# A change to a kernel

A Trainium2 kernel in raw Bass. Each change is traced through the code before it is run; then its result is given, and at the end why.

## The inputs

From the reference program:

~~~python
D_MODEL = 1024
BATCH = 1
SEQ = 256
DEPTH = 1
EPS = 1e-6
CHUNK = 128
SSD_INNER = D_MODEL
SSD_HEADDIM = 64
SSD_HEADS = SSD_INNER // SSD_HEADDIM
SSD_GROUPS = 2
SSD_STATE = 128
SSD_CONV = 4
SSD_CONV_DIM = SSD_INNER + 2 * SSD_GROUPS * SSD_STATE
LRU_WIDTH = D_MODEL
LRU_BLOCKS = 4
LRU_BLOCK = LRU_WIDTH // LRU_BLOCKS
LRU_CONV = 4
LRU_C = 8.0
RET_HEADS = 4
RET_QK_DIM = D_MODEL // (2 * RET_HEADS)
RET_V_DIM = D_MODEL // RET_HEADS
RET_WIDTH = RET_HEADS * RET_V_DIM
ROPE_BASE = 10000.0
FFN_DIM = 3 * D_MODEL
FFN_CONV = 3
N_BRANCHES = 3
IN_SPLITS = (SSD_INNER, SSD_CONV_DIM, SSD_HEADS, LRU_WIDTH, LRU_WIDTH,
             RET_HEADS * RET_QK_DIM, RET_HEADS * RET_QK_DIM, RET_WIDTH, RET_WIDTH,
             N_BRANCHES * D_MODEL)
IN_PROJ_DIM = sum(IN_SPLITS)
DEPTH_2 = 2
CTX_LEN = 256
GRID_W = 64
CONV_W = D_MODEL // 4
CONV_K = 31
MLSTM_DH = 64
MLSTM_W = D_MODEL // 4
MLSTM_HEADS = MLSTM_W // MLSTM_DH
MLSTM_CHUNK = 64
DIFF_DH = 64
Q_BLOCK = 128
def setup_inputs(seed=0):
    out = dict(first_inputs(seed))
    for name, value in second_inputs(seed + 1).items():
        if name != "x":
            out[name + "_2"] = value
    return out
def setup_inputs(seed=0):
    import zlib
    import numpy as np
    out = dict(_drawn_inputs(seed))
    spreads = {}
    factors = {'ssd_conv_b': 3.247,
     'ssd_norm': 4.365,
     'lru_b_a': 8.0,
     'lru_b_i': 8.0,
     'norm_ffn': 3.254,
     'ffn_conv_b': 4.229,
     'norm1_g_2': 5.349,
     'norm2_g_2': 4.538,
     'conv_b_2': 7.593,
     'conv_ln_g_2': 8.0,
     'conv_ln_b_2': 8.0,
     'mlstm_norm_g_2': 8.0,
     'diff_norm_g_2': 7.104,
     'final_g_2': 2.966}
    for name, (base, spread) in spreads.items():
        noise = np.random.default_rng([zlib.crc32(name.encode()), seed]).standard_normal(out[name].shape)
        drawn = base * np.exp(spread * noise) if base else spread * noise
        out[name] = jnp.asarray(drawn.astype(out[name].dtype))
    for name, factor in factors.items():
        out[name] = (out[name] * factor).astype(out[name].dtype)
    return out
~~~

## The kernel

This version passes the check below. Parts that the changes do not touch are left out, as marked.

~~~python
import math
from contextlib import ExitStack
import numpy as np
import concourse.bass as bass
from concourse import mybir
F32 = mybir.dt.float32
F32R = mybir.dt.float32r
U32 = mybir.dt.uint32
ALU = mybir.AluOpType
ACT = mybir.ActivationFunctionType
AX = mybir.AxisListType
P = 128
D = 1024
KT = D // P
T = 256
TT = T // P
# ... lines 17 to 24 left out
ML_H, ML_D = 4, 64
DF_H = 4
CONV_K = 31
PEER_H, TOPK, NK = 8, 16, 128
LAYERS = 2
def small_columns():
    cols = {}
    at = 0
# ... lines 33 to 46 left out
SMALL, N_SMALL = small_columns()
def const_columns():
    cols = {}
    at = 0
# ... lines 51 to 111 left out
        self.tensor, self.size, self.at = tensor, size, 0
    def take(self, *shape):
        n = int(np.prod(shape))
        assert self.at + n <= self.size, (self.at, n, self.size)
        ap = self.tensor[:, self.at:self.at + n]
        self.at += n
        if len(shape) == 2:
            return ap.rearrange("p (a b) -> p a b", b=shape[1])
        if len(shape) == 3:
            return ap.rearrange("p (a b c) -> p a b c", b=shape[1], c=shape[2])
        return ap
def linker(eng, sem):
    n = [0]
    def link(ins):
        n[0] += 1
        ins.then_inc(sem, 1)
        eng.wait_ge(sem, n[0])
    return link
def build(nc, x, smalls, consts, mix_tables, tables, axial, w_in1, w_lru, w_br, w_o1, w_f1, w_f2, ada, w_in2,
          w_out2, w_q2, keys2, peer_u, peer_v, lam, out):
    ctx = ExitStack()
    with ctx:
        def sb(name, shape):
            return ctx.enter_context(nc.sbuf_tensor(name, shape, F32))
        def pair_of(name, shape):
            at = (nc.sbuf_base + 31) // 32 * 32
            return sb(name, shape), nc.alloc_sbuf_tensor_at(name + "_r", shape, F32R, offset=at)
        CS = sb("CS", [P, N_CONST])
        SM = sb("SM", [P, N_SMALL])
        ones = sb("ones", [P, P])
        eps = sb("eps", [P, 8])
        MODS = sb("MODS", [P, LAYERS, 48, 2])
# ... lines 144 to 146 left out
        X = sb("X", [P, KT, 2, T])
        H, H_r = pair_of("H", [P, KT, 2, T])
        n_arena = 36600
        cond = H[:, 2, 0, :].rearrange("p (a b) -> p a b", b=32)
        arena_at = (nc.sbuf_base + 31) // 32 * 32
        arena = sb("arena", [P, n_arena])
        bank = [ctx.enter_context(nc.psum_tensor(f"bank{i}", [P, 512], F32)) for i in range(8)]
# ... lines 154 to 158 left out
        def sm(name):
            o, n = SMALL[name]
            return SM[:, o:o + n]
# ... lines 162 to 164 left out
        ident = cc("ident")
# ... lines 166 to 208 left out
        def col(n, kt, width=P):
# ... lines 210 to 220 left out
        def low(eng, n0, m, a_hi, lows, pre=0):
# ... lines 222 to 263 left out
        class Phase:
            def __init__(self, *names):
                self.names = names
            def __enter__(self):
                self.sems = [nc.alloc_semaphore(n) for n in self.names]
                self.block = nc.Block()
                return (self.block.__enter__(), *self.sems)
            def __exit__(self, *e):
                self.block.__exit__(*e)
                for s in self.sems:
                    nc.gpsimd.sem_clear(s)
                    nc.release_semaphore(s)
# ... lines 276 to 279 left out
        def rms_phase(jobs, parts=None):
            n0 = used[0]
            with Phase("squares", "sums", "roots", "v_chain", "normed", "highs", "first_hi", "first_lo") as (
# ... lines 283 to 321 left out
                def _(dve):
# ... lines 323 to 326 left out
                    for j, (src, dst, gain, shift) in enumerate(jobs):
# ... lines 328 to 332 left out
                        if parts is not None:
                            for kt in range(KT):
                                dve.wait_ge(highs, KT * j + kt + 1)
# ... lines 336 to 341 left out
        A = Space(arena, n_arena)
        with Phase("loaded") as (block, loaded):
            @block.sync
            def _(sp):
                sp.dma_start(X[:, :, 1, :], x[:, :, 1, :]).then_inc(loaded, 16)
# ... lines 347 to 391 left out
        with Phase("tables_in", "by_act", "by_dve", "a_chain", "v_chain", "dt_soft", "a_hi", "p_lo") as (
                block, tables_in, by_act, by_dve, a_chain, v_chain, dt_soft, a_hi, p_lo):
            sems = {"act": by_act, "dve": by_dve}
            @block.sync
            def _(sp):
                for i in range(4):
                    stream(sp, 24 + 4 * i)
                    k = slice(2 * i, 2 * i + 2)
                    sp.dma_start(X[:, k, 0, :], x[:, k, 0, :]).then_inc(tables_in, 16)
# ... lines 401 to 424 left out
            def _(dve):
# ... lines 426 to 428 left out
                dve.tensor_scalar(dtT, bank[0][0:SSD_H, 0:T], sm("dt_bias")[0:SSD_H], None, ALU.add).then_inc(by_dve, 1)
                for b in range(1, 21):
                    _, dst, i = kinds[b]
                    w, bias, nb = (("ssd_conv_w", "ssd_conv_b", 12) if dst is xbc else ("lru_conv_w", "lru_conv_b", 8))
# ... lines 433 to 441 left out
                    ins.then_inc(by_dve, 1)
# ... lines 443 to 447 left out
            def _(act):
                link = linker(act, a_chain)
                for b in range(85):
                    f, dst, i = kinds[b]
                    if b == 5:
                        act.wait_ge(by_dve, 1)
# ... lines 454 to 456 left out
                    if b == 10:
                        act.activation(acsT, acsT, ACT.Ln, bias=1.0).then_inc(dt_soft, 1)
                    if b == 37:
                        for c in range(12):
                            act.wait_ge(by_dve, c + 2)
# ... lines 462 to 468 left out
        A.at = mixer_mark
# ... lines 470 to 477 left out
        with Phase("v_pad", "a_cond", "small_t", "xs_t", "cb_ps", "bc_ps", "y_ps", "yt_ps", "v_small", "v_xs", "v_cb", "v_seg",
# ... lines 479 to 535 left out
            def _(act):
                act.wait_ge(v_pad, 1)
                act.activation(cond[:, :, 0:2], sm("cond").rearrange("p (a b) -> p a b", b=2), ACT.Silu).then_inc(a_cond, 1)
# ... lines 539 to 544 left out
                for t in range(TT):
                    for c in range(2):
                        act.activation(y_tok[:, t, c * 512:(c + 1) * 512], bank[2 * t + c][:, :],
                                       ACT.Copy).then_inc(a_ytok, 1)
# ... lines 549 to 593 left out
        A.at = mixer_mark
        rms_phase([(lambda kt: xbc[:, kt, :], lambda kt: xbc[:, kt, :], column("ssd_norm"), None)])
        A.at = mixer_mark
# ... lines 597 to 600 left out
        with Phase("v_c", "a_lam", "v_r", "a_r", "a_sp", "v_sp", "gates_ps", "a_gates", "a_exp", "v_u2",
# ... lines 602 to 632 left out
            def _(act):
# ... lines 634 to 637 left out
                act.activation(sp_l[:, 0, :], sp_l[:, 0, :], ACT.Ln, bias=1.0).then_inc(a_sp, 1)
                for o in range(LRU_O):
# ... lines 640 to 643 left out
                    act.activation(r_g[:, o, :], bank[o % 4][:, 0:T], ACT.Sigmoid,
                                   bias=sm("lru_b_a")[:, o:o + 1]).then_inc(a_gates, 1)
                    act.activation(i_g[:, o, :], bank[o % 4][:, T:2 * T], ACT.Sigmoid,
                                   bias=sm("lru_b_i")[:, o:o + 1]).then_inc(a_gates, 1)
                act.wait_ge(v_sp, 1)
                act.wait_ge(a_gates, 16)
                for o in range(LRU_O):
                    act.activation(u_t[:, o, :], r_g[:, o, :], ACT.Tanh, scale=sp_l[:, 1, o:o + 1]).then_inc(a_r, 1)
                act.wait_ge(a_r, 8)
                for o in range(LRU_O):
                    act.activation(r_g[:, o, :], r_g[:, o, :], ACT.Exp, scale=sp_l[:, 2, o:o + 1]).then_inc(a_exp, 1)
                for o in range(LRU_O):
                    act.wait_ge(v_u2, o + 1)
                    act.activation(u_t[:, o, :], u_t[:, o, :], ACT.Sqrt).then_inc(a_sqrt, 1)
# ... lines 658 to 690 left out
        A.at = mixer_mark
# ... lines 692 to 699 left out
        with Phase("rot_ps", "v_rot", "rotated", "vt_ps", "a_vt", "sc_ps", "v_sc", "y_ps", "a_y", "a_sq", "norm_ps",
# ... lines 701 to 754 left out
            def _(act):
                for b in range(8):
                    act.wait_ge(vt_ps, b + 1)
                    act.activation(v_tok[:, :, b * P:(b + 1) * P],
                                   bank[2 + b % 2][:, 0:T].rearrange("p (t c) -> p t c", t=TT), ACT.Copy).then_inc(a_vt, 1)
                for h in range(RET_H):
                    act.wait_ge(y_ps, h + 1)
                    act.activation(y_ret[:, 2 * h:2 * h + 2, :],
                                   bank[h % 2][:, :].rearrange("p (t c) -> p t c", t=2), ACT.Copy).then_inc(a_y, 1)
# ... lines 764 to 766 left out
                    act.activation(ysq[:, h % 2, :, :], y_ret[:, 2 * h:2 * h + 2, :], ACT.Square).then_inc(a_sq, 1)
                for h in range(RET_H):
                    act.wait_ge(v_inv, h + 1)
                    act.activation(rs_r[:, h, :], rs_r[:, h, :], ACT.Sqrt).then_inc(a_root, 1)
            @block.vector
            def _(dve):
# ... lines 773 to 791 left out
                for h in range(RET_H):
                    dve.wait_ge(norm_ps, h + 1)
                    link(dve.tensor_scalar(rs_r[:, h, :], bank[4 + h % 2][:, 0:T], 1.0 / T, EPS, ALU.mult, ALU.add))
                    dve.reciprocal(rs_r[:, h, :], rs_r[:, h, :]).then_inc(v_inv, 1)
# ... lines 796 to 805 left out
        with Phase("by_dve", "v_chain") as (block, by_dve, v_chain):
# ... lines 807 to 812 left out
            def _(pe):
                for b in range(24):
                    evac_wait(pe, {"dve": by_dve}, ["dve"] * 24, b, 4)
                    product(pe, n0 + b, bank[b % 4][:, 0:T], lambda kt: branches[b // 8][:, kt, :])
            @block.vector
            def _(dve):
                link = linker(dve, v_chain)
                for b in range(24):
                    br, d = 2 - b // 8, b % 8
                    dve.wait_ge(blocks_done, n0 + b + 1)
                    if b < 8:
                        dve.tensor_tensor(merged[:, d, :], bank[b % 4][:, 0:T], gates[:, br * 8 + d, :],
                                          ALU.mult).then_inc(by_dve, 1)
                    else:
                        dve.tensor_tensor(tm, bank[b % 4][:, 0:T], gates[:, br * 8 + d, :], ALU.mult).then_inc(by_dve, 1)
                        dve.wait_ge(by_dve, b + 1)
                        link(dve.tensor_tensor(merged[:, d, :], merged[:, d, :], tm, ALU.add))
        used[0] += 24
        def residual(n, rhs, gain=None, streams=(1,), kgroups=1):
# ... lines 832 to 834 left out
            with Phase("by_dve") as (block, by_dve):
# ... lines 836 to 839 left out
                def _(pe):
                    for d in range(n):
                        if d >= 4:
                            pe.wait_ge(by_dve, (d - 3) * len(streams))
                        for g in range(kgroups):
                            arrived(pe, n0 + d * kgroups + g)
                            for kt in range(KT):
                                mm = pe.matmul(bank[d % 4][:, 0:width], col(n0 + d * kgroups + g, kt),
                                               rhs(g * KT + kt), start=(g == 0 and kt == 0),
                                               stop=(g == kgroups - 1 and kt == KT - 1))
                            mm.then_inc(blocks_done, 1)
                @block.vector
                def _(dve):
                    for d in range(n):
                        dve.wait_ge(blocks_done, n0 + (d + 1) * kgroups)
                        for j, s in enumerate(streams):
                            ps = bank[d % 4][:, j * T:(j + 1) * T]
                            if gain is None:
                                dve.tensor_tensor(X[:, d, s, :], X[:, d, s, :], ps, ALU.add).then_inc(by_dve, 1)
                            else:
                                dve.scalar_tensor_tensor(X[:, d, s, :], ps, gain(d, s), X[:, d, s, :], ALU.mult,
                                                         ALU.add).then_inc(by_dve, 1)
            used[0] += n * kgroups
        def lambda_init(l):
            return 0.8 - 0.6 * math.exp(-0.3 * l)
        def lambda_of(l):
            return eps[:, 1 + l:2 + l]
# ... lines 867 to 872 stand in the diff
        A.take(FFN_T, T)
        n0 = used[0]
        with Phase("v_conv", "a_gelu", "by_dve", "v_chain", "a_hi", "p_lo", "a_fhi") as (
                block, v_conv, a_gelu, by_dve, v_chain, a_hi, p_lo, a_fhi):
            @block.sync
            def _(sp):
                stream(sp, 48)
            @block.tensor
            def _(pe):
                for b in range(48):
                    if b >= 6:
                        pe.wait_ge(by_dve if b % 2 else v_conv, (b - 6) // 2 + 1)
                    product3(pe, n0, b, p_lo, bank[b % 6][:, 0:T], h_hi, h_lo)
            @block.gpsimd
            def _(pool):
                for b in range(NH, 49):
                    low(pool, n0, b, a_hi, p_lo, pre=NH)
            @block.scalar
            def _(act):
                def keep_high(i):
                    act.wait_ge(by_dve, i + 1)
                    act.activation(f_hi[:, i, :], f[:, i, :], ACT.Copy).then_inc(a_fhi, 1)
                for i in range(FFN_T):
                    if 2 * i + 3 < 49:
                        high(act, n0, 2 * i + 3, a_hi)
# ... lines 898 to 901 left out
                    if 2 * i + 4 < 49:
                        high(act, n0, 2 * i + 4, a_hi)
# ... lines 904 to 906 left out
            def _(dve):
                link = linker(dve, v_chain)
                def up(i):
                    dve.wait_ge(a_gelu, i + 1)
                    dve.wait_ge(blocks_done, n0 + 2 * i + 2)
                    dve.tensor_tensor(f[:, i, :], f[:, i, :], bank[(2 * i + 1) % 6][:, 0:T], ALU.mult).then_inc(by_dve, 1)
                def keep_low(i):
                    dve.wait_ge(a_fhi, i + 1)
                    dve.tensor_tensor(f_lo[:, i, :], f[:, i, :], f_hi[:, i, :].bitcast(F32), ALU.subtract)
                for i in range(FFN_T):
                    y, ps = f[:, i, :], bank[2 * i % 6]
                    w = sm("ffn_conv_w")
                    dve.wait_ge(blocks_done, n0 + 2 * i + 1)
                    link(dve.tensor_scalar(y, ps[:, 0:T], w[:, 48 + i:49 + i], sm("ffn_conv_b")[:, i:i + 1],
# ... lines 921 to 927 left out
                    if 2 <= i < FFN_T - 1:
                        keep_low(i - 2)
                up(FFN_T - 1)
                for i in range(FFN_T - 3, FFN_T):
                    keep_low(i)
# ... lines 933 to 940 stand in the diff
                    sp.dma_start(lamt[:, l, :], lam[l]).then_inc(lam_in, 16)
                stream(sp, 24)
                sp.wait_ge(lam_in, 16 * LAYERS)
            @block.tensor
            def _(pe):
                for b in range(24):
                    d, g = b // 3, b % 3
                    if g == 0 and d >= 4:
                        pe.wait_ge(by_dve, d - 3)
                    if b >= 1:
                        pe.wait_ge(v_lo, b)
                    hi, lo, o = ring_hi[:, b % NH, :], ring_lo[:, (n0 + b) % NS, :], bank[d % 4][:, 0:T]
                    for kt in range(KT):
                        k, c = slice(kt * P, (kt + 1) * P), g * KT + kt
                        pe.matmul(o, hi[:, k], f_hi[:, c, :], start=(c == 0), stop=False)
# ... lines 956 to 961 stand in the diff
                    high(act, n0, b, a_hi)
# ... lines 963 to 971 stand in the diff
                for b in range(1, 5):
                    low(dve, n0, b, a_hi, v_lo, pre=1)
                lp = lamt.rearrange("p l (a b c) -> p (l a) b c", a=2, b=2)
                dve.wait_ge(lam_in, 16 * LAYERS)
                link(dve.tensor_tensor(prod, lp[:, :, 0, :], lp[:, :, 1, :], ALU.mult))
                dve.tensor_reduce(lam2.rearrange("p l a -> p (l a)"), prod, AX.X, ALU.add).then_inc(v_lam, 1)
# ... lines 978 to 989 stand in the diff
                            nl = lambda_of(l)
# ... lines 991 to 997 stand in the diff
            lam_init = lambda_init(l)
            streams = (1,) if last else (0, 1)
            t0 = T if last else 0
            A.at = 0
            mod = MODS[:, l, :, :]
            nlam = lambda_of(l)
            layer_mark = A.at
            A.at = layer_mark
            def norm_jobs(gain, first, ss):
# ... lines 1007 to 1015 stand in the diff
            u_pad = A.take(2, 2, T + CONV_K - 1)
            u_sig = A.take(2, 2 * T)
            mq, mk, mv, mo = (A.take(2, 2 * T) for _ in range(4))
            dq, dk, dv = (A.take(4, 2 * T) for _ in range(3))
            ig = A.take(2 * T)[0:36]
# ... lines 1021 to 1033 left out
            kinds += [(ACT.Copy, mv, i) for i in range(2)]
            kinds += [(ACT.Copy, m, i) for m in (dv, dq, dk) for i in range(4)]
            kinds += [(ACT.Copy, m, i) for m in (mk, mq) for i in range(2)]
# ... lines 1037 to 1042 left out
            with Phase("by_act", "by_dve", "padded", "tables_in", "v_tap", "a_hi", "v_lo", "a_soft", "v_state", "a_en",
                       "tok_ps", "vt_ps", "a_vt", "rot_ps", "v_rot", "v_chain", "a_chain", "mean_ps", "v_cent", "a_csq",
                       "var_ps", "a_root", "v_norm") as (
                    block, by_act, by_dve, padded, tables_in, v_tap, a_hi, v_lo, a_soft, v_state, a_en, tok_ps, vt_ps,
# ... lines 1047 to 1061 left out
                def _(pe):
# ... lines 1063 to 1084 left out
                    for b in range(25):
                        evac_wait(pe, {"act": by_act, "dve": by_dve}, evac, b, 4)
# ... lines 1087 to 1098 left out
                        if b == 20:
                            pe.wait_ge(v_tap, 2 * CONV_K)
                            for i in range(2):
                                mm = pe.matmul(bank[4][:, t0:], ones[:, :], acc[:, i, t0:], start=(i == 0), stop=(i == 1))
                            mm.then_inc(mean_ps, 1)
                        if b == 22:
                            pe.wait_ge(v_cent, 2)
                            for i in range(2):
                                pe.wait_ge(a_csq, i + 1)
                                mm = pe.matmul(bank[4][:, t0:], ones[:, :], csq[:, i, t0:], start=(i == 0), stop=(i == 1))
# ... lines 1109 to 1112 left out
                def _(act):
                    link = linker(act, a_chain)
                    def keep_values(n):
                        act.wait_ge(vt_ps, n + 1)
                        if n < 2:
                            act.wait_ge(padded, 3)
                            act.activation(v_aug[:, :, 2 * n:2 * n + 2, 0:ML_D],
                                           bank[7][:, :].rearrange("p (t h e) -> p t h e", t=4, h=2), ACT.Copy).then_inc(a_vt, 1)
                        else:
# ... lines 1122 to 1127 stand in the diff
                                           scale=ML_D ** -0.5 if dst is mk else 1.0).then_inc(by_act, 1)
                        if b + NH < 25:
                            high(act, n0, b + NH, a_hi)
                        if b == 0:
                            act.wait_ge(by_dve, 1)
                            link(act.activation(Lt, fg, ACT.Abs))
                            link(act.activation(Lt, Lt, ACT.Exp, scale=-1.0))
                            act.activation(Lt, Lt, ACT.Ln, bias=1.0).then_inc(a_soft, 1)
# ... lines 1136 to 1143 stand in the diff
                                act.activation(csq[:, i, t0:], acc[:, i, t0:], ACT.Square, scale=T ** -0.5).then_inc(a_csq, 1)
                        if b == 23:
                            act.wait_ge(var_ps, 1)
                            act.activation(crs[:, t0:], bank[4][:, t0:], ACT.Sqrt, bias=eps[:, 0:1]).then_inc(a_root, 1)
                    for i in range(2):
                        act.wait_ge(v_norm, i + 1)
                        act.activation(mix[:, i, t0:], acc[:, i, t0:], ACT.Silu, bias=sm(f"ln_b{l}")[:, i:i + 1])
                @block.vector
                def _(dve):
                    link = linker(dve, v_chain)
                    gb = sm(f"gate_b{l}")
                    dve.wait_ge(blocks_done, n0 + 1)
                    dve.tensor_scalar(ig, bank[0][0:36, :], gb[0:36], None, ALU.add)
                    dve.tensor_scalar(fg, bank[0][64:100, :], gb[64:100], None, ALU.add).then_inc(by_dve, 1)
                    low(dve, n0, 3, a_hi, v_lo, pre=NH)
                    dve.wait_ge(a_soft, 1)
                    dve.wait_ge(padded, 1)
                    link(dve.scalar_tensor_tensor(Lt, fg, 0.0, Lt, ALU.min, ALU.subtract))
# ... lines 1162 to 1169 left out
                    link(dve.tensor_tensor(ig, ig, Bt, ALU.subtract))
# ... lines 1171 to 1173 left out
                    for i in range(2):
# ... lines 1175 to 1177 left out
                        dve.tensor_tensor(u_pad[:, i, streams[0]:, CONV_K // 2:CONV_K // 2 + T],
                                          bank[3 - 3 * i][:, t0:].rearrange("p (s t) -> p s t", t=T),
                                          u_sig[:, i, t0:].rearrange("p (s t) -> p s t", t=T), ALU.mult).then_inc(by_dve, 1)
                    low(dve, n0, 6, a_hi, v_lo, pre=NH)
                    dve.wait_ge(by_dve, 3)
                    lows = iter(range(7, 20))
                    w = sm(f"conv_w{l}")
                    for k in range(CONV_K):
                        for i in range(2):
# ... lines 1187 to 1189 left out
                            if k == 0:
                                dve.tensor_scalar(y, src, tap, sm(f"conv_b{l}")[:, i:i + 1], ALU.mult, ALU.add).then_inc(v_tap, 1)
# ... lines 1192 to 1269 left out
            with Phase("bc_ps", "sc_ps", "v_z", "a_w", "v_w", "pv_ps", "v_h", "v_chain", "v_hn", "ht_ps", "v_mean", "a_mean",
# ... lines 1271 to 1363 left out
                def _(act):
# ... lines 1365 to 1370 left out
                    def softmax(n):
# ... lines 1372 to 1374 left out
                        for s in range(2):
                            act.wait_ge(v_max, 2 * n + s + 1)
                            act.activation(E[:, n % 2, s, 0:nk], bank[4 + s][:, 0:nk], ACT.Exp,
                                           bias=stats[:, n % 2, s:s + 1], scale=0.125,
                                           accum_out=stats[:, n % 2, 2 + s:3 + s]).then_inc(a_exp, 1)
                    def keep_weights(n):
# ... lines 1381 to 1384 left out
                        act.activation(pT[:, n % 2, 0:nk], bank[6][:, 0:nk], ACT.Copy).then_inc(a_pt, 1)
# ... lines 1386 to 1409 left out
                    act.activation(ms, ms, ACT.Sqrt).then_inc(a_mean, 1)
# ... lines 1411 to 1414 left out
                def _(dve):
# ... lines 1416 to 1522 left out
                    dve.reciprocal(ms, ms).then_inc(v_mean, 1)
                    dve.wait_ge(a_mean, 1)
                    dve.tensor_tensor(hv, hv, mv_.unsqueeze(2).to_broadcast([P, 4 * tall, ML_D]), ALU.mult).then_inc(v_hn, 1)
# ... lines 1526 to 1538 left out
            for s in streams:
# ... lines 1540 to 1547 left out
                W_hi, W_lo = (nc.alloc_sbuf_tensor_at(f"w_{part}{l}{s}", [P, 4, T], F32R,
                                                      offset=arena_at + 4 * (A.at + i * 4 * T))
# ... lines 1550 to 1563 left out
                found = [work.take(3, PEER_H * TOPK) for _ in range(TT)]
# ... lines 1565 to 1569 left out
                wts = SM[:, 0:T]
                n0 = used[0]
                u0, v0 = 8, 8 + NK
                C0, QUADS = 48, T // 4
# ... lines 1574 to 1578 left out
                with Phase("keys_in", "by_q", "s_ps", "a_s", "v_read", "v_diff", "a_e", "v_found", "t_ps", "a_t",
# ... lines 1580 to 1592 left out
                    def _(pool):
                        def low(m, it=None):
                            pool.wait_ge(a_hi, turns(it, m + 1 - NH))
                            slot = (n0 + m) % NS
                            pool.tensor_tensor(ring_lo[:, slot, :], ring[:, slot, :], ring_hi[:, m % NH, :].bitcast(F32),
                                               ALU.subtract).then_inc(p_lo, 1)
# ... lines 1599 to 1604 left out
                    def _(pe):
                        def parts_of(m, o):
                            hi, lo = ring_hi[:, m % NH, :], ring_lo[:, (n0 + m) % NS, :]
                            for kt in range(KT):
# ... lines 1609 to 1611 left out
                                mm = pe.matmul(o, lo[:, k], x_hi_[:, kt, :], start=False, stop=(kt == KT - 1))
# ... lines 1613 to 1622 left out
                        def up(c, it=None):
                            if it is None and c >= C0:
                                pe.wait_ge(v_ulo, c - C0 + 1)
# ... lines 1626 to 1628 left out
                                pe.wait_ge(by_q, c + 5)
                            else:
                                pe.wait_ge(a_gelu, turns(it, c - 3))
                            parts_of(u0 + c, bank[4 + c % 4][:, 0:T])
                        def turn_found(n):
                            pe.wait_ge(v_found, n + 1)
# ... lines 1635 to 1644 stand in the diff
                                mm = pe.matmul(bank[q % 4][:, u * P:(u + 1) * P], hotA[:, q % 2, u, :], hotB[:, q % 2, u, :],
                                               start=True, stop=True)
                            mm.then_inc(g_ps, 1)
                        def down(c, it=None):
                            m = v0 + c
                            pe.wait_ge(v_lo, turns(it, c + 1))
# ... lines 1651 to 1654 left out
                            for t in range(TT):
# ... lines 1656 to 1711 left out
                    def _(act):
                        def high(m, it=None):
# ... lines 1714 to 1716 left out
                            act.activation(ring_hi[:, m % NH, :], ring[:, (n0 + m) % NS, :], ACT.Copy).then_inc(a_hi, 1)
# ... lines 1718 to 1722 left out
                        def keep_scores(n):
                            for b in range(4):
                                act.wait_ge(s_ps, 2 * n + b % 2 + 1)
                                act.activation(SC[n][:, 8 * (b % 2) + b // 2:8 * (b % 2) + 8:2, :],
                                               bank[b][:, :].rearrange("p (h n) -> p h n", h=4), ACT.Copy).then_inc(a_s, 1)
                        def softmax(n):
                            act.wait_ge(v_diff, n + 1)
                            act.activation(top[n], top[n], ACT.Exp).then_inc(a_e, 1)
# ... lines 1731 to 1738 stand in the diff
                            high(b + NH)
                        gelu(0)
                        keep_scores(0)
                        gelu(1)
                        gelu(2)
                        keep_scores(1)
# ... lines 1745 to 1754 left out
                        for c in range(40, C0):
                            gelu(c)
                        keep_found(1)
                        def gelu_late(c):
                            t = 4 * built(c)
                            act.wait_ge(blocks_done, n0 + u0 + c + 1)
                            if c >= C0 + 4:
                                act.wait_ge(v_late, c - C0 - 3)
# ... lines 1763 to 1767 left out
                        def keep_rest(q):
                            act.wait_ge(v_g, q + 1)
                            f = first_row[q]
                            act.activation(S[:, f:, 4 * q:4 * q + 4],
                                           bank[q % 4][:, :].rearrange("p (t k) -> p k t", t=4)[:, f:, :],
                                           ACT.Copy).then_inc(a_rest, 1)
                        def weights(c, it=None):
# ... lines 1775 to 1777 left out
                            act.activation(W_hi[:, c % 4, :], w, ACT.Copy).then_inc(a_whi, 1)
# ... lines 1779 to 1787 left out
                        act.wait_ge(v_late, NK - C0)
                        def early_act(k):
                            if ahead and k < KT:
                                act.activation(S[:, k, :], X[:, k, e, :], ACT.Square, scale=D ** -0.5).then_inc(e_sq, 1)
                            if ahead and k == 14:
                                act.wait_ge(e_sum, 1)
                                act.activation(S[:, KT, :], bank[4][:, 0:T], ACT.Sqrt, bias=eps[:, 0:1]).then_inc(e_root, 1)
                            if ahead and 15 <= k < 19:
                                for kt in (2 * k - 30, 2 * k - 29):
                                    act.wait_ge(e_norm, kt + 1)
                                    act.activation(H_r[:, kt, 1 - e, :], H[:, kt, e, :], ACT.Identity,
                                                   bias=mod[:, 24 + kt, e:e + 1]).then_inc(e_high, 1)
# ... lines 1800 to 1818 left out
                    def _(dve):
# ... lines 1820 to 1842 left out
                        for n in range(TT):
# ... lines 1844 to 1861 left out
                            dve.tensor_tensor(t, t, zsum[:, 1, :].unsqueeze(2).to_broadcast([P, PEER_H, TOPK]),
                                              ALU.subtract).then_inc(v_diff, 1)
# ... lines 1864 to 1873 left out
                        def hit_keys(q):
# ... lines 1875 to 1877 left out
                            dve.tensor_tensor(hotB[:, q % 2, :, :], cc("iota").unsqueeze(1).to_broadcast([P, 4, P]),
                                              cols_[:, r].unsqueeze(2).to_broadcast([P, 4, P]), ALU.is_equal).then_inc(v_col, 1)
                        def weigh_keys(q):
# ... lines 1881 to 1884 left out
                            dve.tensor_tensor(hotB[:, q % 2, :, :], hotB[:, q % 2, :, :],
                                              wts[:, r].unsqueeze(2).to_broadcast([P, 4, P]), ALU.mult).then_inc(v_hot, 1)
# ... lines 1887 to 1898 left out
                        def low_up(c):
                            m = u0 + c
                            dve.wait_ge(a_hi, m + 1 - NH)
                            slot = (n0 + m) % NS
                            dve.tensor_tensor(ring_lo[:, slot, :], ring[:, slot, :], ring_hi[:, m % NH, :].bitcast(F32),
                                              ALU.subtract).then_inc(v_ulo, 1)
                        def split(c, it=None):
# ... lines 1906 to 1909 left out
                            dve.tensor_tensor(W_lo[:, c % 4, :], w, W_hi[:, c % 4, :].bitcast(F32),
                                              ALU.subtract).then_inc(v_w, 1)
                        def low(c, it=None):
                            m = v0 + c
                            dve.wait_ge(a_hi, turns(it, m + 1 - NH))
# ... lines 1915 to 1926 stand in the diff
                                gate(q)
                                if q + 2 < QUADS:
                                    hit_keys(q + 2)
                            if c + 2 < NK:
                                low_up(c + 2)
# ... lines 1932 to 1934 left out
                            if c > C0:
# ... lines 1936 to 1941 left out
                        def early_dve(k):
                            if ahead and k == 13:
                                dve.wait_ge(e_root, 1)
                                early_link(dve.reciprocal(S[:, KT, :], S[:, KT, :]))
                            if ahead and 14 <= k < 18:
                                for kt in (2 * k - 28, 2 * k - 27):
                                    dve.scalar_tensor_tensor(H[:, kt, e, :], X[:, kt, e, :], mod[:, 32 + kt, e:e + 1],
                                                             S[:, KT, :], ALU.mult, ALU.mult).then_inc(e_norm, 1)
                            if ahead and k >= 16:
                                kt = k - 16
                                dve.wait_ge(e_high, kt + 1)
                                dve.scalar_tensor_tensor(H_r[:, kt, e, :], H[:, kt, e, :], mod[:, 24 + kt, e:e + 1],
                                                         H_r[:, kt, 1 - e, :].bitcast(F32), ALU.add, ALU.subtract)
# ... lines 1955 to 1975 left out
                with Phase("a_y", "t_ps", "v_x", "first_hi", "first_lo") as (block, a_y, t_ps, v_x, first_hi, first_lo):
# ... lines 1977 to 1980 left out
                    def _(act):
                        for c in range(2):
                            for t in range(TT):
                                act.activation(y_tok[:, t, c * 512:(c + 1) * 512], bank[2 * t + c][:, :],
                                               ACT.Copy).then_inc(a_y, 1)
# ... lines 1986 to 2001 left out
                    def _(dve):
                        for b in range(8):
                            dve.wait_ge(t_ps, b + 1)
                            dve.scalar_tensor_tensor(X[:, b, s, :], bank[4 + b % 4][:, 0:T], mod[:, 40 + b, s:s + 1],
                                                     X[:, b, s, :], ALU.mult, ALU.add).then_inc(v_x, 1)
        A.at = 0
        rms_phase([(xl, hl, column("final_g"), None)])
        with Phase("stored") as (block, stored):
            @block.sync
            def _(sp):
                sp.dma_start(out, H[:, :, 1, :]).then_inc(stored, 16)
# ... lines 2013 to 2023 left out
def lay_out(i):
    z = np.zeros
    sm = z((P, N_SMALL), np.float32)
# ... lines 2027 to 2110 left out
~~~

## The check

Each version is built for the chip and then run in the instruction-level simulator with its race detector on. The run must end, and the outputs must be finite and agree with the reference within bounds. A version can fail by a data race, a semaphore race, a deadlock, NaN or inf, wrong values, a read of memory that it has not written, or a refusal by the build. The simulator fills memory that was never written with NaN and refuses most reads of bytes that still belong to an earlier tile.

## Change 1, to the kernel above

~~~diff
--- before.py
+++ after.py
@@ -867,6 +867,8 @@
         residual(8, lambda kt: merged[:, kt, :])
         A.at = 0
         rms_phase([(xl, hl, column("norm_ffn"), None)], lambda j, kt: (h_hi(kt), h_lo(kt)))
+        h_high = nc.alloc_sbuf_tensor_at("h_high0", [P, KT, 2, T], F32R, offset=arena_at)
+        A.at = KT * 2 * T
         f_lo = nc.alloc_sbuf_tensor_at("f_low", [P, FFN_T, T], F32R, offset=arena_at + 4 * A.at)
         f = A.take(FFN_T, T)
         f_hi = nc.alloc_sbuf_tensor_at("f_high", [P, FFN_T, T], F32R, offset=arena_at + 4 * A.at)
@@ -933,8 +935,9 @@
         used[0] += 48
         n0 = used[0]
         lam2, prod, lamt = A.take(LAYERS, 2), A.take(2 * LAYERS, 64), A.take(LAYERS, 256)
-        with Phase("by_dve", "lam_in", "v_chain", "v_lam", "a_lam", "a_hi", "v_lo") as (
-                block, by_dve, lam_in, v_chain, v_lam, a_lam, a_hi, v_lo):
+        c_sq, c_rs = A.take(KT, T), A.take(T)
+        with Phase("by_dve", "lam_in", "v_chain", "v_lam", "a_lam", "a_hi", "v_lo", "sq_c", "sum_c", "root_c", "norm_c", "high_c") as (
+                block, by_dve, lam_in, v_chain, v_lam, a_lam, a_hi, v_lo, sq_c, sum_c, root_c, norm_c, high_c):
             @block.sync
             def _(sp):
                 for l in range(LAYERS):
@@ -956,6 +959,12 @@
                         pe.matmul(o, hi[:, k], f_lo[:, c, :], start=False, stop=False)
                         mm = pe.matmul(o, lo[:, k], f_hi[:, c, :], start=False, stop=(c == 3 * KT - 1))
                     mm.then_inc(blocks_done, 1)
+                    if 5 <= b < 9:
+                        for k in (2 * b - 10, 2 * b - 9):
+                            pe.wait_ge(sq_c, k + 1)
+                            mm = pe.matmul(bank[4][:, 0:T], ones[:, :], c_sq[:, k, :], start=(k == 0), stop=(k == KT - 1))
+                        if b == 8:
+                            mm.then_inc(sum_c, 1)
             @block.scalar
             def _(act):
                 for b in range(1, 24):
@@ -963,9 +972,33 @@
                     if b == 5:
                         act.wait_ge(v_lam, 1)
                         act.activation(lam2, lam2, ACT.Exp).then_inc(a_lam, 1)
+                    if 1 <= b < 5:
+                        for k in (2 * b - 2, 2 * b - 1):
+                            act.activation(c_sq[:, k, :], X[:, k, 0, :], ACT.Square, scale=D ** -0.5).then_inc(sq_c, 1)
+                    if b == 11:
+                        act.wait_ge(sum_c, 1)
+                        act.activation(c_rs, bank[4][:, 0:T], ACT.Sqrt, bias=eps[:, 0:1]).then_inc(root_c, 1)
+                    if 17 <= b < 21:
+                        for k in (2 * b - 34, 2 * b - 33):
+                            act.wait_ge(norm_c, k + 1)
+                            act.activation(h_high[:, k, 0, :], H[:, k, 0, :], ACT.Identity,
+                                           bias=MODS[:, 0, k, 0:1]).then_inc(high_c, 1)
             @block.vector
             def _(dve):
                 link = linker(dve, v_chain)
+                def context(b):
+                    if b == 14:
+                        dve.wait_ge(root_c, 1)
+                        link(dve.reciprocal(c_rs, c_rs))
+                    if 15 <= b < 19:
+                        for k in (2 * b - 30, 2 * b - 29):
+                            dve.scalar_tensor_tensor(H[:, k, 0, :], X[:, k, 0, :], MODS[:, 0, 8 + k, 0:1], c_rs,
+                                                     ALU.mult, ALU.mult).then_inc(norm_c, 1)
+                    if 20 <= b < 24:
+                        for k in (2 * b - 40, 2 * b - 39):
+                            dve.wait_ge(high_c, k + 1)
+                            dve.scalar_tensor_tensor(H_r[:, k, 0, :], H[:, k, 0, :], MODS[:, 0, k, 0:1],
+                                                     h_high[:, k, 0, :].bitcast(F32), ALU.add, ALU.subtract)
                 def add(d):
                     dve.wait_ge(blocks_done, n0 + 3 * d + 3)
                     dve.tensor_tensor(X[:, d, 1, :], X[:, d, 1, :], bank[d % 4][:, 0:T], ALU.add).then_inc(by_dve, 1)
@@ -978,12 +1011,14 @@
                 for l in range(LAYERS):
                     for first, name in ((8, "norm1"), (32, "norm2")):
                         g = MODS[:, l, first:first + 8, :]
-                        dve.scalar_tensor_tensor(g, g, 1.0, sm(f"{name}{l}").unsqueeze(2).to_broadcast([P, 8, 2]),
-                                                 ALU.add, ALU.mult)
+                        gain = dve.scalar_tensor_tensor(g, g, 1.0, sm(f"{name}{l}").unsqueeze(2).to_broadcast([P, 8, 2]),
+                                                        ALU.add, ALU.mult)
+                link(gain)
                 for d in range(8):
                     add(d)
                     for b in range(3 * d + 5, min(3 * d + 8, 24)):
                         low(dve, n0, b, a_hi, v_lo, pre=1)
+                        context(b)
                     if d == 1:
                         dve.wait_ge(a_lam, 1)
                         for l in range(LAYERS):
@@ -991,7 +1026,7 @@
                             link(dve.tensor_tensor(nl, lam2[:, l, 1:2], lam2[:, l, 0:1], ALU.subtract))
                             link(dve.tensor_scalar(nl, nl, -lambda_init(l), None, ALU.add))
         used[0] += 24
-        A.at = 0
+        A.at = KT * 2 * T
         rms_phase([(xl, xl, column("norm_final"), None)])
         for l in range(LAYERS):
             last = l == LAYERS - 1
@@ -1007,9 +1042,10 @@
                 return [((lambda kt, s=s: X[:, kt, s, :]), (lambda kt, s=s: H[:, kt, s, :]),
                          (lambda kt, s=s: mod[:, gain + kt, s:s + 1]), (lambda kt, s=s: mod[:, first + kt, s:s + 1])) for s in ss]
             A.at = (A.at + 7) // 8 * 8
-            XH = nc.alloc_sbuf_tensor_at(f"h_high{l}", [P, KT, 2, T], F32R, offset=arena_at + 4 * A.at)
+            XH = nc.alloc_sbuf_tensor_at(f"h_high{l}", [P, KT, 2, T], F32R, offset=arena_at + 4 * A.at) if l else h_high
             XW = A.take(KT * 2 * T)
-            rms_phase(norm_jobs(8, 0, (0, 1)), lambda j, kt: (XH[:, kt, j, :], H_r[:, kt, j, :]))
+            todo = (0, 1) if l else (1,)
+            rms_phase(norm_jobs(8, 0, todo), lambda j, kt: (XH[:, kt, todo[j], :], H_r[:, kt, todo[j], :]))
             MT = A.take(N_MIX)
             mix = A.take(8, 2 * T)
             mix_mark = A.at
@@ -1122,6 +1158,8 @@
                             act.activation(dv_tok[:, :, (n - 2) * P:(n - 1) * P],
                                            bank[7][:, :].rearrange("p (t c) -> p t c", t=4), ACT.Copy).then_inc(a_vt, 1)
                     for b, (f, dst, i) in enumerate(kinds):
+                        if 9 <= b < 15:
+                            keep_values(b - 9)
                         if evac[b] == "act":
                             act.wait_ge(blocks_done, n0 + b + 1)
                             act.activation(dst[:, i, first_of(b):], bank[b % 4][:, first_of(b):], f,
@@ -1136,8 +1174,6 @@
                         if b == 4:
                             act.wait_ge(v_state, 1)
                             act.activation(En, En, ACT.Exp, scale=-1.0).then_inc(a_en, 1)
-                        if 9 <= b < 15:
-                            keep_values(b - 9)
                         if b == 21:
                             for i in range(2):
                                 act.wait_ge(v_cent, i + 1)
@@ -1635,10 +1671,12 @@
                             if n:
                                 pe.wait_ge(a_t, n)
                             for i in range(3):
-                                mm = pe.transpose(bank[0][:, i * P:(i + 1) * P], found[n][:, i, :], ident)
+                                mm = pe.transpose(bank[3][:, i * P:(i + 1) * P], found[n][:, i, :], ident)
                             mm.then_inc(t_ps, 1)
                         def build(q):
                             pe.wait_ge(v_hot, q + 1)
+                            if q == 3:
+                                pe.wait_ge(a_t, TT)
                             if q >= 4:
                                 pe.wait_ge(a_rest, q - 3)
                             for u in range(4):
@@ -1731,8 +1769,8 @@
                         def keep_found(n):
                             act.wait_ge(t_ps, n + 1)
                             act.activation(R[:, :, n * P:(n + 1) * P],
-                                           bank[0][:, 0:256].rearrange("p (a b) -> p a b", a=2), ACT.Copy)
-                            act.activation(wts[:, n * P:(n + 1) * P], bank[0][:, 256:384], ACT.Copy).then_inc(a_t, 1)
+                                           bank[3][:, 0:256].rearrange("p (a b) -> p a b", a=2), ACT.Copy)
+                            act.activation(wts[:, n * P:(n + 1) * P], bank[3][:, 256:384], ACT.Copy).then_inc(a_t, 1)
                         for b in range(8):
                             act.wait_ge(blocks_done, n0 + b + 1)
                             act.activation(qT[:, b, :], bank[4 + b % 4][:, 0:T], ACT.Copy).then_inc(by_q, 1)
@@ -1915,12 +1953,13 @@
                             slot = (n0 + m) % NS
                             dve.tensor_tensor(ring_lo[:, slot, :], ring[:, slot, :], ring_hi[:, m % NH, :].bitcast(F32),
                                               ALU.subtract).then_inc(v_lo, 1)
-                        low_up(C0)
-                        dve.wait_ge(a_t, TT)
+                        dve.wait_ge(a_t, 1)
                         for q in range(2):
                             hit_keys(q)
                             weigh_keys(q)
+                        low_up(C0)
                         low_up(C0 + 1)
+                        dve.wait_ge(a_t, TT)
                         for c in range(C0, NK):
                             quads = quads_at(c)
                             for q in quads:
~~~

### Trace

1. The diff, in order.
 - FFN setup: `h_high` is placed at arena offset 0 with 4096 floats, and `A.at` becomes 4096.
 - Lambda/down phase: scratch `c_sq` (2048) and `c_rs` (256), five semaphores; PE accumulates into `bank[4]` at b 5..8.
 - ACT in that phase: squares at b 1..4, root at 11, highs at 17..20.
 - DVE: `context(b)`, a kept handle `gain` with `link(gain)`, and the call after each `low`.
 - norm_final: scratch starts at 4096.
 - Layer 0: `XH` is `h_high`; `rms_phase` does stream 1 only.
 - Mixer ACT: `keep_values` moves ahead of the evacuation of block b.
 - PEER: found transposes and their reads go from `bank[0]` to `bank[3]`; `build(3)` waits `a_t` >= 2; the DVE start waits `a_t` >= 1, does quads 0 and 1, both `low_up`s, then waits for 2.

2. Space. FFN_T is 3072/128 = 24, so `f` is 6144 floats, at 4096..10240, and `f_lo` lies on `f` as before. `f_hi` takes 10240..16384. lam2 4, prod 256 and lamt 512 end at 17156; c_sq and c_rs end at 19460, under 36600. `h_high` at 0..4096 overlaps none of them. The `A.at = 0` rms before it ended with its block. The name `h_high0` is allocated once, because the later allocation has `if l else h_high`.

3. Does `h_high` survive until layer 0 reads it? norm_final takes scratch from 4096. In the loop `A.at = 0`, then `XW = A.take(4096)` covers the same bytes, and the layer's rms scratch again starts at 4096. The H rows of stream 0 must also survive: norm_final has source and destination `xl`, and layer 0 now writes H and H_r for s=1 only. `todo[j]` with j=0 gives 1, so the high goes to `XH[:, kt, 1, :]`. Both halves hold.

4. Squares and sum. ACT b=1 writes k 0,1; b=4 writes k 6,7; `sq_c` reaches 8. PE b=5 takes k 0,1 (waits 1,2), b=8 takes k 6,7 (waits 7,8), with start at k=0 and stop at k=7. The main product uses `bank[d % 4]`, so bank 4 has its own accumulation group; the PSUM page of the Trainium skill confines a first-matmul clear to its own bank. At b=8 `sum_c` is attached to the last of these matmuls, a different instruction from the one carrying `blocks_done`.

5. Could the new waits form a cycle? DVE does low 1..4, then for d: add(d), low 3d+5..3d+7. ACT at b=11 has issued high(11), then waits for PE block 8's sum. Block 8 needs low(8), issued at d=1 after add(1), which needs blocks 3..5. `blocks_done` for block 5 precedes its sum matmuls, and those need only early squares. ACT's b=5 `v_lam` wait needs DVE low 1..4 only. DVE b=14 (d=3) waits `root_c`, set by ACT at 11 before high(14). No cycle here.

6. Middle and last trips. DVE b=15 does norms k 0,1 and b=18 does k 6,7. ACT b=17 waits norm_c 1,2; b=19 waits 5,6, from DVE b=17, whose low needs only high(17); b=20 waits 7,8 from DVE b=18. DVE b=20 waits high_c 1,2; b=23 (d=6, the last) waits 7,8, made by ACT b=20. Each wait looks backward, and d=7 has an empty range. So all eight rows get norm, high and low.

7. Data hazards in that chain. `c_rs`: ACT writes, DVE waits `root_c`, and the in-place reciprocal is linked before its readers. The VectorE page warns that a same-engine read of a fresh scalar can be stale without a semaphore. The gains `MODS[:, 0, 8+k, 0:1]` come from the first of four gain writes, and only the last is linked. The queue is strict FIFO, and the wait on the last write's completion stands before any context read. ACT reads the shifts 0..7, which the gain writes (8..15, 32..39) do not touch. H is DVE-written, ACT waits `norm_c`, DVE waits `high_c`, then overwrites H in place at the same address. Eps column 0 differs from the lambda columns 1 and 2.

8. Values. Scale D^-0.5 squared and summed over 1024 gives the mean; Sqrt with eps and reciprocal give the norm. Gain 8+k and shift k match `norm_jobs(8, 0, ...)`. X stream 0 is not modified by add(d), which touches stream 1, nor by norm_final. Whoever waits for its load in the tables phase is left out; the load belongs to a much earlier phase. H stream 0 is no operand of the down product, which reads f_hi and f_lo.

9. Moved `keep_values`. At b=9 ACT now waits `vt_ps` 1 before evacuating block 9 and before high(9+NH). Could PE need either first? kinds has dv 7..10, dq 11..14, dk 15..18, mk 19,20, mq 21,22, and mv directly before dv at 5,6. So n=b-9 transposes block b-4 (n=0 is block 5, n=5 is block 10), which ACT has already evacuated. The PE lines placing the transposes are left out. If they stand near PE block b, that block's high was issued at b-NH and its bank needs block b-4 gone, both earlier. Nothing printed makes a cycle; this stays partly open.

10. Bank 3 for the found transposes. Can turn_found(0) overwrite scores still being read? keep_scores(1) reads banks 0..3, bank 3 last, between gelu(2) and later gelus. PE's up(c) waits `a_gelu` c-3, so after up(7) (wait 4) gelu(3) has finished and thus all of keep_scores(1). PE's placement of turn_found is left out; ACT's keep_found(0) comes no earlier than the elided lines after keep_scores(1), and keep_found(1) after gelu(47). Between n=0 and n=1, `pe.wait_ge(a_t, n)` protects the bank.

11. Early quads. Quads 0 and 1 use tokens 0..7, all in the n=0 half (0..127) of R and wts. `a_t` 1 sits on the wts copy, issued after the R copy on the same in-order ACT. ACT's n=1 writes are columns 128..255, disjoint. build(0) and build(1) write banks 0 and 1 while bank 3 may be in use; build(2) uses bank 2; build(3) waits `a_t` 2. Quads from 2 on come after `dve.wait_ge(a_t, TT)`. Later builds into bank 3 are behind `a_rest`.

12. Does the earlier write of hotA/hotB hit `found[1]`, still read by PE? Their placement is left out. The hot buffers must live through all 64 quads, found only until the transposes, so aliasing is possible but not shown.

13. Cycle at the PEER start? DVE now waits `a_t` 1 before low_up(C0). PE needs `v_ulo` only from up(48); ACT takes keep_found(0) before its gelu(40..47). low_up(48) and (49) still precede the wait for 2, so a turn_found(1) placed beyond up(48) would still be reached.

14. Weighing. No printed line shows a fault. The riskiest accesses are the bank 3 overwrite by turn_found(0), closed by the `a_gelu` wait in up, and the early hot writes, closed for R and wts by `dve.wait_ge(a_t, 1)` and the disjoint halves. The remaining doubt is in elided placement. The forecast is a pass, with a data race as the main alternative.

Verdict before the run: it passes the check (chance of passing: 77 in 100).

### Result

The version passed the check.

## Why change 1 passed

A near version read memory that it had not written, or went out of bounds:

~~~text
RuntimeError: Attempt to read data for sbuf tensor h_high0_8541 (id: 22) accessed memory that's potentially conflicting with
  - context_high_5632 (line 870, 
~~~

From that version to this one:

~~~diff
--- before.py
+++ after.py
@@ -868,5 +868,5 @@
         A.at = 0
         rms_phase([(xl, hl, column("norm_ffn"), None)], lambda j, kt: (h_hi(kt), h_lo(kt)))
-        c_hi = nc.alloc_sbuf_tensor_at("context_high", [P, KT, 2, T], F32R, offset=arena_at)
+        h_high = nc.alloc_sbuf_tensor_at("h_high0", [P, KT, 2, T], F32R, offset=arena_at)
         A.at = KT * 2 * T
         f_lo = nc.alloc_sbuf_tensor_at("f_low", [P, FFN_T, T], F32R, offset=arena_at + 4 * A.at)
@@ -982,5 +982,5 @@
                         for k in (2 * b - 34, 2 * b - 33):
                             act.wait_ge(norm_c, k + 1)
-                            act.activation(c_hi[:, k, 0, :], H[:, k, 0, :], ACT.Identity,
+                            act.activation(h_high[:, k, 0, :], H[:, k, 0, :], ACT.Identity,
                                            bias=MODS[:, 0, k, 0:1]).then_inc(high_c, 1)
             @block.vector
@@ -999,5 +999,5 @@
                             dve.wait_ge(high_c, k + 1)
                             dve.scalar_tensor_tensor(H_r[:, k, 0, :], H[:, k, 0, :], MODS[:, 0, k, 0:1],
-                                                     c_hi[:, k, 0, :].bitcast(F32), ALU.add, ALU.subtract)
+                                                     h_high[:, k, 0, :].bitcast(F32), ALU.add, ALU.subtract)
                 def add(d):
                     dve.wait_ge(blocks_done, n0 + 3 * d + 3)
@@ -1043,5 +1043,5 @@
                          (lambda kt, s=s: mod[:, gain + kt, s:s + 1]), (lambda kt, s=s: mod[:, first + kt, s:s + 1])) for s in ss]
             A.at = (A.at + 7) // 8 * 8
-            XH = nc.alloc_sbuf_tensor_at(f"h_high{l}", [P, KT, 2, T], F32R, offset=arena_at + 4 * A.at)
+            XH = nc.alloc_sbuf_tensor_at(f"h_high{l}", [P, KT, 2, T], F32R, offset=arena_at + 4 * A.at) if l else h_high
             XW = A.take(KT * 2 * T)
             todo = (0, 1) if l else (1,)
~~~

The easiest place to break is the handover of the stream 0 highs. They are now written in the down-product phase, but layer 0's mixer reads them much later through `XH`. The bytes survive because scratch starts at `A.at = KT * 2 * T`, both in the FFN phases and before norm_final, and `XW = A.take(KT * 2 * T)` reserves them again in the layer.

Surviving bytes are not enough. In the near version the highs went through `c_hi`, named "context_high", while layer 0 allocated a second tensor "h_high0" at the same arena offset. Its reduced `todo` rewrote only stream 1. The message says a read of `h_high0_8541` met memory potentially conflicting with `context_high_5632`. Reading bytes last written under another tensor's name is what the simulator refused; that rule comes from the message and the check's text. The pair is named, though the message is cut off, so the reading instruction is likely a stream 0 use of `XH`.

This version allocates `h_high` once, writes and reads it in the down phase, and reuses that handle through `if l else h_high`. The refusal concerns the handle, since address and data are the same. Neither version's behaviour on a chip was run.

The trace in hindsight. The forecast was right. Steps 2 and 3 decided it, but only in part: step 2 treats the single `h_high0` as a matter of allocating a name once, and step 3 follows byte survival. Neither states that a read through a second tensor would be refused.

Step 5 is false in "needs DVE low 1..4 only": `v_lam` also stands behind `dve.wait_ge(lam_in, 16 * LAYERS)`, which is 32, and the product and reduce.

Steps 9, 10, 12 and 13 rested on left-out lines. Step 9's "ACT has already evacuated" depends on the unprinted `evac`, and step 14 calls bank 3 closed although the place of `turn_found(0)` is unprinted. The pass settles those orders, and the possible overlap of the hot buffers with `found`, for the simulator run only.

To carry over. When a change computes a buffer in an earlier phase than its reader, check that the bytes stay reserved in between and that writer and reader use the same tensor handle, because this simulator refuses most reads of bytes last written through another tensor placed at the same address.
